# A change to a kernel

A Trainium2 kernel in raw Bass. Each change is traced through the code before it is run; then its result is given, and at the end why.

## The inputs

From the reference program:

~~~python
D_MODEL = 2048
BATCH = 1
SEQ = 256
DEPTH = 1
DEC_BATCH = 8
DEC_SEQ = 1
PAST_LEN = 2048
PAGE_SIZE = 128
HEAD_DIM = 128
H_DN = 8
H_MOBA = 8
W_DN = H_DN * HEAD_DIM
W_MOBA = H_MOBA * HEAD_DIM
W_MIX = W_DN + W_MOBA
CONV_W = 4
CONV_CH = 3 * W_DN
DN_CHUNK = 64
MOBA_BLOCK = 256
MOBA_TOPK = 3
MOBA_Q_CHUNK = 16
N_BUCKETS = 32
MAX_DISTANCE = 128
N_MEM = 256
H_X = 4
W_X = H_X * HEAD_DIM
D_FF = -(-(8 * D_MODEL) // (3 * 256)) * 256
ALPHA = (2 * DEPTH) ** 0.25
BETA_INIT = (8 * DEPTH) ** -0.25
LN_EPS = 1e-5
RMS_EPS = 1e-6
L2_EPS = 1e-6
OFF_ZA = 3 * W_DN
OFF_BA = 4 * W_DN
OFF_AA = OFF_BA + H_DN
OFF_QB = OFF_AA + H_DN
OFF_KB = OFF_QB + W_MOBA
OFF_VB = OFF_KB + W_MOBA
W_IN_COLS = OFF_VB + W_MOBA
kernel_name = 'hybrid_gdn_moba_decoder_step'
~~~

The reference program's inputs, by name, type and shape:

~~~text
x_prompt: float32 [1, 256, 2048]
x_sample: float32 [8, 1, 2048]
cache_k: float32 [1, 160, 128, 8, 128]
cache_v: float32 [1, 160, 128, 8, 128]
cache_mem_k: float32 [1, 8, 256, 4, 128]
cache_mem_v: float32 [1, 8, 256, 4, 128]
state_dn: float32 [1, 8, 8, 128, 128]
state_conv: float32 [1, 8, 3, 3072]
page_table: int32 [8, 16]
mem_prompt: float32 [1, 256, 2048]
w_in: float32 [1, 2048, 7184]
dn_conv_w: float32 [1, 4, 3072]
dn_a_log: float32 [1, 8]
dn_dt_bias: float32 [1, 8]
dn_norm_w: float32 [1, 128]
w_out: float32 [1, 2048, 2048]
rel_bias: float32 [32, 8]
x_wq: float32 [1, 2048, 512]
x_wkv: float32 [1, 2048, 1024]
x_wo: float32 [1, 512, 2048]
ffn_w1: float32 [1, 2048, 11264]
ffn_w2: float32 [1, 5632, 2048]
ln_g: float32 [1, 3, 2048]
ln_b: float32 [1, 3, 2048]
~~~

## The kernel

This version passes the check below. Parts that the changes do not touch are left out, as marked.

~~~python
from contextlib import ExitStack
import math
import numpy as np
import concourse.bass as bass
from concourse import mybir
F32 = mybir.dt.float32
F32R = mybir.dt.float32r
I32 = mybir.dt.int32
U32 = mybir.dt.uint32
ACT = mybir.ActivationFunctionType
ALU = mybir.AluOpType
AXX = mybir.AxisListType.X
ds = bass.ds
# ... lines 14 to 19 left out
H = 8
HX = 4
# ... lines 22 to 26 left out
TOPK = 3
# ... lines 28 to 39 left out
_C = {}
# ... lines 41 to 79 left out
class Steps:
    def __init__(self, sem, names, start=0):
        self.sem, self.start = sem, start
        self.n = len(names)
        self.order = {name: j + 1 for j, name in enumerate(names)}
        assert len(self.order) == self.n, names
    def at(self, name, i=0):
# ... lines 87 to 89 left out
def wait(eng, steps, name, i=0):
    eng.wait_ge(steps.sem, steps.at(name, i))
def build(nc, a, o):
    ctx = ExitStack()
    with ctx:
        def sb(name, shape, dt=F32, stack=ctx):
            return stack.enter_context(nc.sbuf_tensor(name, shape, dt))
        def sem(name):
            return ctx.enter_context(nc.semaphore(name))
# ... lines 99 to 103 left out
        C = sb("C", [P, C_COLS])
        def const(name, rows=P):
            at, w = _C[name]
            return C[0:rows, at:at + w]
# ... lines 108 to 142 left out
        at = 0
        def small(width, rows_=P):
            nonlocal at
            at += width
            return kv_flat[0:rows_, at - width:at]
# ... lines 148 to 162 left out
        assert at <= 8 * T
# ... lines 164 to 176 left out
        def two(index):
            at = 9 * 4 * P + index * 2 * P
            return chain[:, at:at + 2 * P].rearrange("p (w n) -> p w n", n=P)
# ... lines 180 to 182 left out
        def span(room, at, width, rows_=P):
            return room[0:rows_, at:at + width]
# ... lines 185 to 201 left out
        V_SLOT = 2 * TOPK * P
# ... lines 203 to 217 left out
        v_pages = [span(x, at_, V_SLOT).rearrange("p (t n) -> p t n", t=2 * TOPK) for x, at_ in v_rooms]
        pid_row = C[0:1, _C["onehot_p"][0]:_C["onehot_p"][0] + 384].bitcast(I32)
# ... lines 220 to 223 left out
        def state_half(b, half):
            room_, at = s_rooms[b][half]
            return span(room_, at, HALF).rearrange("p (h n) -> p h n", h=4)
# ... lines 227 to 245 left out
        at = 0
        def room(width, rows_=P):
            nonlocal at
            at += width
            return spare[0:rows_, at - width:at]
# ... lines 251 to 257 left out
        assert at <= C_COLS - _C["levels"][0]
# ... lines 259 to 288 left out
            "cv0", "cv1", "cv1a", "cv2", "cv2a"])
        s_pool = steps("s_pool", ["ab0", "neg", "relr"])
        q_pool, q_dve = (steps(f"q_{e}", [name]) for e, name in (("pool", "clear"), ("dve", "spread")))
        a_pe = steps("a_pe", ["norm"])
        a_act = steps("a_act", ["silu_qk", "silu_s", "silu_v", "square", "log", "rsq"])
        a_dve = steps("a_dve", [f"t{k}{s}" for s in range(3) for k in range(4)] + ["smp"])
        a_nrm = steps("a_nrm", ["q", "k"])
        a_pool = steps("a_pool", ["edge"])
        n_act, n_pe, n_dve = (steps(f"n_{e}", names) for e, names in (("act", ["sq", "log", "rsq"]), ("pe", ["sum"]),
                                                                    ("dve", ["q", "k"])))
        se_act = steps("se_act", ["rows0"])
        se_dve = steps("se_dve", ["rows1", "gate", "best", "best_i", "best_f", "picked", "pick", "page_f", "page_i"])
        d_ptab, d_pid, pid_back = sem("d_ptab"), sem("d_pid"), sem("pid_back")
        lv = range(LEVELS)
        b_pe = steps("b_pe", ["gcb", "kk", "kt", "qk", "vt"] + [f"{n}{l}" for l in lv[1:-1] for n in ("t1_", "xt_")] +
                     [f"{n}{LEVELS - 1}" for n in ("t1_", "yt_", "xt_")] + ["kc", "u0", "s1", "u1", "s2", "o", "rms"])
        b_act = steps("b_act", ["egb", "dec", "kcn", "u0", "s1", "u1", "sq", "oc", "log", "rsq"])
        b_dve = steps("b_dve", ["da", "qd", "at0", "rk", "kd", "qkd", "vb", "ct", "t1_0", "x_0", "y_1"] +
                      [n for l in lv[1:-2] for n in (f"t1_{l}", f"x_{l}", f"y_{l + 1}")] +
                      [f"t1_{LEVELS - 2}", f"x_{LEVELS - 2}", f"t1_{LEVELS - 1}", f"y_{LEVELS - 1}", "y_end", "sdec", "sf", "ow"])
        b_mask = steps("b_mask", ["tg"] + [f"cm{l}" for l in lv])
        e_pe = steps("e_pe", ["own", "pt", "pown"])
        e_act = steps("e_act", ["exp", "pt"])
        e_dve = steps("e_dve", ["prod", "last"] + [f"c{n}" for n in range(BLOCKS)] +
                      ["own", "max", "rsum", "norm", "diag", "pown", "pv"])
        e_pool = steps("e_pool", ["zp", "zk"])
        e_out = sem("e_out")
        c_pe = steps("c_pe", ["tv", "sc", "tp", "oo"])
        c_act = steps("c_act", ["tv", "e", "tp"])
# ... lines 318 to 324 stand in the diff
        g_act = steps("g_act", ["r0", "r1"])
        g_dve = steps("g_dve", ["kqp", "clear", "a", "k", "zk", "qk", "gq", "zq", "v0", "v1", "keep", "r0", "r1", "so"])
        w_pe = steps("w_pe", ["turn"])
        w_act = steps("w_act", ["rows"])
        w_dve = steps("w_dve", ["rows", "out"])
        u_out = sem("u_out")
        h_in, h_ub = ([sem(f"{n}{s}") for s in range(2)] for n in ("h_in", "h_ub"))
        h_out = [sem(f"h_out{s}") for s in range(2)]
        h_dve = steps("h_dve", ["g", "k", "s"])
        f_pe = steps("f_pe", ["rms", "read2", "read3"])
        f_act = steps("f_act", ["sq", "log", "rsq", "hi2", "hi3", "hi0", "hi1"])
        f_dve = steps("f_dve", ["ow", "lo2", "oz", "lo3", "lo0", "lo1"])
        k_full = [sem(f"k_full{s}") for s in range(K_RING)]
        k_used = sem("k_used")
        d_resid = sem("d_resid")
        sum_done, sq_made, sq_added = (sem(n) for n in ("sum_done", "sq_made", "sq_added"))
        SUMS, SQUARES = (0, 16, 16, 32), (0, 16, 16, 32)
        q4 = range(4)
        LN_PARTS = [slice(0, 2), slice(2, 4), slice(4, 8), slice(8, 12), slice(12, 14), slice(14, 16)]
        NG = len(LN_PARTS)
        ROUND = (0, None, 1)
        l_pe = steps("l_pe", ["sum", "var"])
        l_act = steps("l_act", ["log", "rstd"] + [f"{n}{g}" for g in range(NG) for n in "ah"])
        l_dve = steps("l_dve", ["mean", "msq", "var", "vmax", "c0", "c1", "n0", "n1", "c2", "n2", "c3", "n3", "c4", "n4", "c5", "n5"])
        l_lo = steps("l_lo", [f"lo{g}" for g in range(NG)])
        xk_full, xv_full = sem("xk_full"), [sem(f"xv_full{g}") for g in range(2)]
        m_act, m_dve = (steps(f"m_{e}", [f"{n}{g}" for g in range(PARTS)]) for e, n in (("act", "h"), ("dve", "l")))
        x_pool = steps("x_pool", ["zero"])
        x_pe = steps("x_pe", ["sc", "ss", "pt", "st", "v0", "out", "v1", "so", "half", "sum", "sq"])
# ... lines 354 to 356 left out
        r_dve = steps("r_dve", ["gb", "l0", "l1", "half", "l2", "l3", "l4", "s1", "s2", "s3", "s4", "sum", "p1", "p2", "p3", "p4", "sq",
# ... lines 358 to 362 left out
        STAGES = {}
# ... lines 364 to 369 left out
        KEY_UNITS = 4 * STAGES["a"][1]
        PAIR_FIRST, PAIR_SPAN = 11, 8
        A_, B_, C_, D_ = 2, 3, 4, 5
        def pair_at(u):
            p, r = divmod(u - PAIR_FIRST, PAIR_SPAN)
# ... lines 375 to 381 left out
        BURST_UNITS = sorted([u for u in range(KEY_UNITS) if u not in (5, 9)] + [18, 26])
        def bursts_at(u):
            return [j for j in range(KEY_UNITS) if BURST_UNITS[j] == u]
        def groups_at(u, end):
            group = 2 * (u - KEY_UNITS - 3) + end - 1
            return (group,) if 0 <= group < 16 else ()
        FIRST_HEAD = KEY_UNITS + 3
        FIRST_Z = KEY_UNITS + 8
        block = ctx.enter_context(nc.Block())
        def load_unit(sp, turn, u, src, nk=KC):
# ... lines 392 to 397 left out
        def lower(eng, turn, u, nk=KC):
            eng.wait_ge(hi_done, turn * 4 + (u + 1))
            eng.wait_ge(raw_used, turn * 4 + (u + 2))
            eng.tensor_tensor(wl[:, u % 2, 0:nk], raw[:, u % 2, 0:nk], wh[:, u % 2, 0:nk].bitcast(F32),
# ... lines 402 to 406 left out
        def products(pe, out, s, w_at, x_hi, x_lo, nk, before=lambda k: None, after=lambda k: None, done=None, order=(),
                     read=None, read_at=()):
            order = tuple(order) or tuple(range(nk))
# ... lines 410 to 427 left out
        def lower_half(eng, turn, u, half):
            part = slice(half * KC // 2, (half + 1) * KC // 2)
            if not half:
                eng.wait_ge(hi_done, turn * 4 + (u + 1))
                eng.wait_ge(raw_used, turn * 4 + (u + 2))
            ins = eng.tensor_tensor(wl[:, u % 2, part], raw[:, u % 2, part], wh[:, u % 2, part].bitcast(F32), ALU.subtract)
            if half:
                ins.then_inc(raw_used, 1)
        def unit_done(eng, turn, u):
            eng.wait_ge(mm_done, turn * 4 + (u + 3))
# ... lines 438 to 444 left out
                last = nc.tensor.matmul(out, wl[:, u % 2, k], xh[:, k], start=False, stop=(k == KC - 1))
                if k == KC - 1:
                    last.then_inc(mm_done, 1)
                if k % 2:
                    between(8 * u + k // 2)
        def w_tile(w, i):
            return w[ds(i, 1)].rearrange("a p k n -> p (a k) n")
        KTAIL = 56 - 24
        def k_slot(m):
            r = m % K_RING
            if r < K_RING - 2:
                return kring[:, r].rearrange("p h t -> p (h t)")
            return sraw[:, (r - (K_RING - 2)) * H * P:(r - (K_RING - 3)) * H * P]
        XH, XL = (lambda k: xh[:, k]), (lambda k: xl[:, k])
        WIDE, FIRST_WIDE = T + 8, 5
        wide_h, wide_l = (x[:].rearrange("p k n -> p (k n)")[:, KC * T - (KC - FIRST_WIDE) * WIDE:KC * T]
                          .rearrange("p (k n) -> p k n", n=WIDE) for x in (xh, xl))
        RH = lambda k: rx[:, 0, k, 0:T + 2] if k < FIRST_WIDE else wide_h[:, k - FIRST_WIDE, 0:T + 2]
        RL = lambda k: rx[:, 1, k, 0:T + 2] if k < FIRST_WIDE else wide_l[:, k - FIRST_WIDE, 0:T + 2]
        RAW_UNITS = 8
        BANKS = [M[:, 2], M[:, 3], M[:, 4], M[:, 5], psum_g[:, 0], psum_g[:, 1], M[:, 2], M[:, 3]]
        def ffn_bank(u, peeled):
            return BANKS[u] if peeled else psum_g[:, u % 2]
        def settle(eng):
            eng.wait_ge(d_const, 16)
        GROUPS = [("w1a", "w2a", 0, 16), ("w1b", "w2b", 16, 16), ("w1c", "w2c", 32, 12)]
        E_OUT = 16 * 3
        END = STAGES["w2c"][0] + STAGES["w2c"][1]
# ... lines 473 to 491 stand in the diff
            turn, n = STAGES["q"]
            sp.wait_ge(raw_used, 1)
            parts = [slice(per * g, per * (g + 1)) for g in range(PARTS)]
            first, second, third = (w_tile(a["w_in_t"], KTAIL + u) for u in range(3))
            for g, part in enumerate(parts):
                end = g == PARTS - 1
                sp.dma_start(x_in[:, part], a["x_t"][:, part]).then_inc(d_x[g], 16)
                sp.dma_start(raw[:, 0, part], first[:, part]).then_inc(raw_full[0] if end else d_w[g], 16)
                sp.dma_start(raw[:, 1, part], second[:, part]).then_inc(raw_full[1] if end else d_v[g], 16)
            for g, part in enumerate(parts):
                wait(sp, s_dve, f"lw{g}")
                sp.dma_start(raw[:, 0, part], third[:, part]).then_inc(raw_full[0] if g == PARTS - 1 else d_y[g], 16)
            sp.dma_start(C[:, 0:P], a["constants"][:, 0:P]).then_inc(d_eye, 16)
            load_unit(sp, turn, 3, w_tile(a["w_in_t"], KTAIL + 3))
            sp.dma_start(C[:, P:], a["constants"][:, P:]).then_inc(d_const, 16)
            sp.dma_start(conv_w[:].rearrange("p j c -> p (j c)"), a["conv_w_t"]).then_inc(d_tabs, 16)
            for g, name in enumerate(("ln_g_t", "ln_b_t")):
                sp.dma_start(ln_gb[:, g].rearrange("p l c -> p (l c)"), a[name]).then_inc(d_tabs, 16)
            sp.dma_start(sc, a["state_conv_t"]).then_inc(d_tabs, 16)
            for r in range(NSAMP):
                sp.dma_start(ptab_i[r * H:(r + 1) * H], a["page_table"][r:r + 1].to_broadcast([H, PAGES])).then_inc(d_ptab, 16)
            k_pages, page_turns = a["cache_k_t"], a["page_turns"]
            def load_pages(j, part=range(4)):
                _, pages = nc.values_load_multi_w_load_instructions(
                    page_turns[j:j + 1], engines={mybir.EngineType.SP}, min_val=0, max_val=k_pages.shape[0] - 1)
                for p in part:
                    m = 4 * j + p
                    sp.wait_ge(k_used, m + 1)
                    sp.dma_start(k_slot(m), k_pages[ds(pages[p], 1)].rearrange("a d n -> d (a n)"))\
                      .then_inc(k_full[m % K_RING], 16)
            for u in range(4, 4 * n):
                load_unit(sp, turn + u // 4, u % 4, w_tile(a["w_in_t"], KTAIL + u))
                half = u - 4
                load_pages(half // 2, range(2 * (half % 2), 2 * (half % 2) + 2))
            turn, n = STAGES["a"]
            def mixer_tile(u):
                i, s = divmod(u, 4)
                if u >= FIRST_Z:
                    return w_tile(a["w_in_t"], 24 + u - FIRST_Z)
                if u >= KEY_UNITS:
                    return w_tile(a["w_in_t"], KTAIL + 16 + u - KEY_UNITS)
                return w_tile(a["w_in_t"], i + (8 * s if s < 3 else KTAIL + 8))
            load_unit(sp, turn, 0, mixer_tile(0))
            for u in range(KEY_UNITS):
                load_unit(sp, turn, u + 1, mixer_tile(u + 1))
                for j in bursts_at(u):
                    if j >= 2:
                        load_pages(j)
            turn_out, n_out = STAGES["out"]
# ... lines 541 to 548 stand in the diff
                        sp.dma_start(state_half(b, s), a["state_dn"][0, b, 4 * s:4 * s + 4].rearrange("h d e -> d h e"))\
                          .then_inc(d_state[b // 4], 16)
            ahead(33)
            ahead(34)
            ahead(35)
            wait(sp, se_dve, "page_i")
            sp.dma_start(pid_scratch, page_i[:, 0:6]).then_inc(d_pid, 16)
            sp.wait_ge(d_pid, 16)
            sp.dma_start(pid_row, pid_scratch.rearrange("r (a n) -> a (r n)", a=1)).then_inc(pid_back, 16)
            sp.wait_ge(pid_back, 16)
            values(0)
            ahead(36)
            values(1)
            ahead(37)
            wait(sp, e_dve, f"c{BLOCKS - 1}")
            values(2)
            ahead(38)
            for group in range(3, 15, 2):
                values(group)
                values(group + 1)
                ahead(39 + (group - 3) // 2)
            values(15)
            wait(sp, b_dve, "ow", 3)
            load_states(0, 4)
            ahead(45)
            sp.wait_ge(s_out, 64)
            sp.wait_ge(v_used, 14)
            load_states(4, 7)
            sp.wait_ge(v_used, 15)
# ... lines 578 to 613 left out
            for g, part in enumerate(LN_PARTS):
# ... lines 615 to 623 left out
        def _(pool):
            nc.gpsimd.memset(ab, 0.0).then_inc(s_pool.sem, 1)
            wait(pool, s_pool, "ab0")
            nc.gpsimd.memset(relb[32:33], NEG).then_inc(s_pool.sem, 1)
            pool.wait_ge(d_small, 64)
            wait(pool, s_pool, "neg")
            nc.gpsimd.tensor_copy(relr, relb[0:32].unsqueeze(1).to_broadcast([32, 8, 8])).then_inc(s_pool.sem, 1)
            nc.gpsimd.memset(qz, 0.0).then_inc(q_pool.sem, 1)
            turn, n = STAGES["a"]
            def over(row, n=4):
                return row.unsqueeze(1).to_broadcast([P, n, P])
            def keep_edge(i):
                pool.wait_ge(psum_free, 4 * (turn + i) + 5)
                nc.gpsimd.tensor_copy(edge[:, i:i + 17:8], pj[:, i:i + 17:8, SEQ - 3:T]).then_inc(a_pool.sem, 1)
            keep_edge(0)
            keep_edge(1)
            wait(pool, s_act, "ghc")
            settle(pool)
            def decays(p):
                if p:
                    wait(pool, b_dve, "ow", p - 1)
                nc.gpsimd.tensor_tensor(tg, over(const("tri")), g_hc[:, 2 * p:2 * p + 2].rearrange("p h c -> p (h c)")
                                        .unsqueeze(2).to_broadcast([P, 4, P]), ALU.mult).then_inc(b_mask.sem, 1)
            def level(p, l):
                if l == 0:
                    wait(pool, b_dve, "at0", p)
                elif l == 1:
                    wait(pool, b_dve, "ct", p)
                else:
                    wait(pool, b_pe, f"t1_{l - 1}", p)
                mask = C[:, _C["levels"][0] + l * P:_C["levels"][0] + (l + 1) * P]
                nc.gpsimd.tensor_tensor(cm, at0, over(mask), ALU.mult).then_inc(b_mask.sem, 1)
# ... lines 656 to 663 stand in the diff
                for l in lv:
                    level(p, l)
                keep_edge(2 * p + 3)
                store_state(p)
            pool.wait_ge(k_used, K_RING + NSAMP * PAGES)
            nc.gpsimd.memset(zp_flat, 0.0).then_inc(e_pool.sem, 1)
            pool.wait_ge(psum_free, 4 * turn + KEY_UNITS + 2)
            pool.dma_start(o["kv"][:, 0:8], kv[:, 0:8]).then_inc(e_out, 16)
            pool.wait_ge(pid_back, 16)
            values(0)
# ... lines 674 to 682 stand in the diff
            pool.wait_ge(v_used, 14)
            nc.gpsimd.memset(zk, 0.0).then_inc(e_pool.sem, 1)
            for s in range(2):
                pool.wait_ge(d_state[s], 16 * 8)
            pool.wait_ge(psum_free, 4 * turn + FIRST_Z + 2)
            wait(pool, a_pool, "edge", STAGES["a"][1] - 1)
            pool.dma_start(o["kv"][:, 8:16], kv[:, 8:16]).then_inc(e_out, 16)
            pool.dma_start(o["edge"], edge[:]).then_inc(e_out, 16)
            pool.dma_start(o["conv_kept"], a["state_conv"][0, :, 1:3]).then_inc(conv_kept, 16)
            mix_room_free(pool)
            pool.dma_start(mem_in[:], a["mem_t"]).then_inc(d_mem, 16)
            nc.gpsimd.memset(xqz, 0.0).then_inc(x_pool.sem, 1)
            for b in range(NSAMP):
                wait(pool, m_act, f"h{b // 2}")
                pool.dma_start(xk[:, b], a["mem_k_t"][b]).then_inc(xk_full, 16)
            wait(pool, x_pe, "ss")
            for b in range(NSAMP):
                pool.dma_start(xv(b), a["mem_v_t"][b]).then_inc(xv_full[b // 4], 16)
            wait(pool, x_act, "mv")
            wait(pool, x_dve, "mv")
            for name, tile in (("mem_k", mem_k), ("mem_v", mem_v)):
                pool.dma_start(o[name], tile[:]).then_inc(mem_out, 16)
            def load_state(b):
                s = b % 2
                pool.dma_start(state[:, s], a["state_dn"][0, b].rearrange("h d e -> d h e")).then_inc(h_in[s], 16)
                pool.dma_start(ub[:, s].rearrange("p h n -> p (h n)"),
                               bass.AP(u_scratch.tensor, b * H * P, [[0, P], [1, H * P]])).then_inc(h_ub[s], 16)
            wait(pool, x_pe, "v1")
            pool.wait_ge(mem_out, 32)
# ... lines 712 to 722 left out
        def _(act):
# ... lines 724 to 793 left out
            def project(u):
# ... lines 795 to 798 left out
                if u == KEY_UNITS + 4:
# ... lines 800 to 810 left out
                if u >= KEY_UNITS:
                    to = kv[:, H + u - KEY_UNITS]
# ... lines 813 to 843 left out
                wait(act, b_pe, "u0", p)
                nc.scalar.mul(kcn, halves(A_), -1.0).then_inc(b_act.sem, 1)
                nc.scalar.copy(uu_c[:, 0], halves(A_, 1)).then_inc(b_act.sem, 1)
            def first_state(p):
                wait(act, b_pe, "s1", p)
                nc.scalar.copy(s1, halves(B_)).then_inc(b_act.sem, 1)
            def second_chunk(p):
                wait(act, b_pe, "u1", p)
                nc.scalar.copy(uu_c[:, 1], halves(C_)).then_inc(b_act.sem, 1)
            def outputs(p):
                wait(act, b_pe, "o", p)
                nc.scalar.activation(flat4(at0), M[:, A_], ACT.Square).then_inc(b_act.sem, 1)
                nc.scalar.copy(flat4(oc), M[:, A_]).then_inc(b_act.sem, 1)
            def output_norms(p):
                wait(act, b_pe, "rms", p)
                act.preload_act_table_set("natural_log_exp_and_others")
                nc.scalar.activation(flat4(t1), M[:, C_], ACT.Ln, bias=RMS_EPS, scale=1.0 / P).then_inc(b_act.sem, 1)
                wait(act, b_act, "log", p)
                nc.scalar.activation(flat4(t1), flat4(t1), ACT.Exp, scale=-0.5).then_inc(b_act.sem, 1)
            def value_rows(j):
                wait(act, c_pe, "tv", j)
                nc.scalar.copy(vk_rows.rearrange("p w n -> p (w n)"), M[:, D_, 0:256]).then_inc(c_act.sem, 1)
            def exps(j):
                wait(act, c_dve, "mx", j)
                nc.scalar.activation(att_p[:, 0:P], M[:, 1, 0:P], ACT.Exp, bias=astat[:, 0, 0:1], accum_out=astat[:, 1, 0:1])
                nc.scalar.activation(att_p[:, P:3 * P], M[:, 1, P:3 * P], ACT.Exp, bias=astat[:, 0, 1:2],
                                     accum_out=astat[:, 1, 1:2]).then_inc(c_act.sem, 1)
            def turned(j):
                wait(act, c_pe, "tp", j)
# ... lines 873 to 878 stand in the diff
                j = u - FIRST_HEAD
                if u == KEY_UNITS:
                    act.wait_ge(k_used, K_RING + NSAMP * PAGES)
                    nc.scalar.copy(sraw[0:64, 0:1024].rearrange("p (g n) -> p g n", g=2), M[0:64, 0:2]).then_inc(se_act.sem, 1)
                    load_slope(0)
                    load_slope(1)
                elif u == KEY_UNITS + 1:
                    wait(act, a_act, "silu_s", n - 1)
                    nc.scalar.activation(smp_rs, smp[:, 0:16], ACT.Square).then_inc(n_act.sem, 1)
                elif u == KEY_UNITS + 2:
                    wait(act, n_pe, "sum")
                    nc.scalar.activation(smp_rs.rearrange("p c b -> p (c b)"), M[:, 1, 0:P], ACT.Ln, bias=L2_EPS).then_inc(n_act.sem, 1)
                    wait(act, n_act, "log")
                    nc.scalar.activation(smp_rs, smp_rs, ACT.Exp, scale=-0.5).then_inc(n_act.sem, 1)
                elif u == KEY_UNITS + 3:
                    wait(act, e_pe, "pown")
                    nc.scalar.copy(pt.rearrange("p t n -> p (t n)"), M[:, 0, 0:384]).then_inc(e_act.sem, 1)
                if 0 <= j - 1 < H:
                    turned(j - 1)
                if r == 0:
                    decays(p)
                elif r == 5:
                    first_state(p)
                elif r == 6:
                    outputs(p)
                if 0 <= j < H:
                    value_rows(j)
                if u in (UNITS - 4, UNITS - 3):
                    s = u - (UNITS - 4)
# ... lines 908 to 912 left out
                if u == KEY_UNITS + 11:
                    act.wait_ge(v_used, 16)
                    wait(act, g_dve, "clear")
                    for g in range(2):
                        ins = nc.scalar.copy(v_rows[32 * g:32 * g + 8].rearrange("p s n -> p (s n)"),
                                             M[32 * g:32 * g + 8, 0, 0:256])
                    ins.then_inc(w_act.sem, 1)
                elif u == UNITS - 1:
                    wait(act, f_pe, "rms")
                    act.preload_act_table_set("natural_log_exp_and_others")
                    nc.scalar.activation(f_tmp[:, 1].rearrange("p h b -> p (h b)"), M[:, 4, 256:320], ACT.Ln, bias=RMS_EPS,
                                         scale=1.0 / P).then_inc(f_act.sem, 1)
                    wait(act, f_act, "log")
                    nc.scalar.activation(f_tmp[:, 1], f_tmp[:, 1], ACT.Exp, scale=-0.5).then_inc(f_act.sem, 1)
                    act.preload_act_table(ACT.Silu)
                    wait(act, w_dve, "out")
                    for g in range(2):
                        wait(act, f_pe, f"read{2 + g}")
                        nc.scalar.copy(xh[:, 8 + 4 * g:12 + 4 * g], qb[:, 4 * g:4 * g + 4]).then_inc(f_act.sem, 1)
                if u == UNITS - 2:
                    wait(act, g_dve, "so")
                    nc.scalar.activation(f_tmp[:, 0], so, ACT.Square).then_inc(f_act.sem, 1)
                project(u)
                if r == 4:
                    first_chunk(p)
                elif r == 5:
                    second_chunk(p)
                elif r == 6:
                    output_norms(p)
                i = u // 4 - 1
                if 0 <= i < n and u % 4 == 0:
# ... lines 944 to 954 stand in the diff
            wait(act, z_dve, "oz", H - 1)
            wait(act, f_dve, "oz")
            for g in range(2):
                nc.scalar.copy(xh[:, 4 * g:4 * g + 4], pj[:, 4 * g:4 * g + 4]).then_inc(f_act.sem, 1)
            def square(i, turn, u, m):
                act.wait_ge(psum_free, 4 * turn + u + 3)
                if u >= 2:
                    act.wait_ge(sq_added, SUMS[i] + u)
                nc.scalar.activation(xt[:, u % 2], m, ACT.Square).then_inc(sq_made, 1)
            def layer_norm(i, before={}, after={}):
                r = ROUND[i]
                wait(act, l_dve, "vmax", r)
                nc.scalar.activation(rstd[:], rstd[:], ACT.Ln, bias=LN_EPS).then_inc(l_act.sem, 1)
                wait(act, l_act, "log", r)
                nc.scalar.activation(rstd[:], rstd[:], ACT.Exp, scale=-0.5).then_inc(l_act.sem, 1)
                for g, part in enumerate(LN_PARTS):
                    if g in before:
                        before[g]()
                    wait(act, l_dve, f"n{g}", r)
                    for k in range(part.start, part.stop):
                        ins = nc.scalar.activation(xf[:, k], xf[:, k], ACT.Identity, bias=ln_gb[:, 1, i, k:k + 1],
                                                   scale=ln_gb[:, 0, i, k:k + 1])
                    if i == 2:
                        ins.then_inc(y_ready, 1)
                        continue
                    ins.then_inc(l_act.sem, 1)
                    wait(act, l_act, f"a{g}", r)
                    nc.scalar.copy(xh[:, part], xf[:, part]).then_inc(l_act.sem, 1)
# ... lines 983 to 1057 left out
            wait(act, r_dve, "half")
# ... lines 1059 to 1092 left out
            for s1_, s2_, first, nk in GROUPS:
# ... lines 1094 to 1104 left out
                if not last:
                    with act.Fori(0, n) as i:
                        for u in range(4):
                            upper_next(act, i + turn, u)
                            if s2_ == "w2a":
                                m = xf[:, ds(i * 4 + u, 1)].rearrange("p a n -> p (a n)")
                                act.wait_ge(scl_done, i * 4 + (u + 1))
                                nc.scalar.activation(m, m, ACT.Identity, bias=ln_gb[:, 1, 1, ds(i * 4 + u, 1)],
                                                     scale=ln_gb[:, 0, 1, ds(i * 4 + u, 1)]).then_inc(aff_done, 1)
                                act.wait_ge(aff_done, i * 4 + (u + 1))
                                nc.scalar.copy(xh[:, ds(i * 4 + u, 1)].rearrange("p a n -> p (a n)"), m).then_inc(up_done, 1)
# ... lines 1116 to 1130 left out
        def _(dve):
# ... lines 1132 to 1206 left out
            for b in range(NSAMP):
                at = b * H * 32 + (b % 4) * H
                ins = nc.vector.tensor_copy(qz_flat[:, at:at + 33 * 7 + 1:33], qb[:, :, SEQ + b])
# ... lines 1210 to 1233 left out
            def delta(p, s):
# ... lines 1235 to 1270 left out
                elif 5 <= s < 5 + 2 * LEVELS:
                    l, xy = divmod(s - 5, 2)
# ... lines 1273 to 1333 left out
            def pick_pages():
                wait(dve, se_dve, "picked")
                wait(dve, s_act, "ptab")
                for half in range(2):
                    last = nc.vector.tensor_tensor(
                        pick_page[:, :, half], picked[:],
                        ptab[:].rearrange("p (n s) -> p s n", s=2)[:, half:half + 1].to_broadcast([64, TOPK, BLOCKS]), ALU.mult)
# ... lines 1341 to 1352 left out
            def own_products():
                dve.wait_ge(psum_free, 4 * turn + KEY_UNITS + 2)
# ... lines 1355 to 1360 left out
            def gather_blocks(first, last):
                for n_ in range(first, last):
                    block_n = sraw[0:64, 256 * n_:256 * (n_ + 1)]
                    if n_:
                        wait(dve, e_dve, f"c{n_ - 1}")
                    for j in range(TOPK):
                        dst = probs[:, 256 * j:256 * (j + 1)]
                        if n_ == 0:
                            ins = nc.vector.tensor_scalar(dst, block_n, picked[:, j, 0:1], None, ALU.mult)
                        else:
                            ins = nc.vector.scalar_tensor_tensor(dst, block_n, picked[:, j, n_:n_ + 1], dst, ALU.mult, ALU.add)
# ... lines 1372 to 1454 left out
            for u in range(UNITS):
# ... lines 1456 to 1461 left out
                if u == KEY_UNITS + 3:
# ... lines 1463 to 1469 left out
                if u == KEY_UNITS:
# ... lines 1471 to 1475 left out
                if u == KEY_UNITS + 3:
                    spread(0)
                    nc.vector.tensor_copy(pown.rearrange("p b h -> p (b h)"), M[:, 0, 384:448]).then_inc(e_dve.sem, 1)
                elif 0 < u - KEY_UNITS - 3 < NSAMP:
                    spread(u - KEY_UNITS - 3)
                step(2)
                i, c = divmod(u, 4)
# ... lines 1483 to 1488 left out
                if u == KEY_UNITS:
# ... lines 1490 to 1494 left out
                elif u == KEY_UNITS + 1:
                    gather_blocks(3, 6)
                elif u == KEY_UNITS + 2:
                    gather_blocks(6, BLOCKS)
                    largest()
                elif u == KEY_UNITS + 5:
                    sample_scales()
                    sample_products()
                elif u == KEY_UNITS + 9:
# ... lines 1504 to 1506 left out
                elif u == KEY_UNITS + 10:
# ... lines 1508 to 1510 left out
                elif u == KEY_UNITS + 11:
# ... lines 1512 to 1551 left out
            def layer_norm(i, between={}):
                at = lambda name: between[name]() if name in between else None
# ... lines 1554 to 1557 left out
                at("msq")
# ... lines 1559 to 1564 left out
                def centre(g):
                    x = xf[:, LN_PARTS[g]]
                    nc.vector.tensor_tensor(x, x, mean[:].unsqueeze(1).to_broadcast([P, x.shape[1], T]),
                                            ALU.subtract).then_inc(l_dve.sem, 1)
                def scale(g):
                    x = xf[:, LN_PARTS[g]]
                    wait(dve, l_dve, f"c{g}", ROUND[i])
                    nc.vector.tensor_tensor(x, x, rstd[:].unsqueeze(1).to_broadcast([P, x.shape[1], T]),
# ... lines 1573 to 1583 left out
                at("n1")
                if i == 0:
# ... lines 1586 to 1589 left out
                    at("n2")
# ... lines 1591 to 1593 left out
                    at("n3")
# ... lines 1595 to 1598 left out
                    at("n5")
# ... lines 1600 to 1695 left out
            for u in range(3):
# ... lines 1697 to 1700 left out
                for at_, banks in (((4 * u, M[:, 0:4, 0:T]),) if u % 2 == 0 else
                                   ((4 * u, M[:, 4:6, 0:T]), (4 * u + 2, psum_g[:, :, 0:T]))):
                    dst = xf[:, at_:at_ + banks.shape[1]]
# ... lines 1704 to 1706 left out
            wait(dve, x_pe, "half")
# ... lines 1708 to 1735 left out
            def gated_pair(u, unit_, pair, j):
                half = (u // 2) % 2
# ... lines 1738 to 1740 left out
                nc.vector.scalar_tensor_tensor(gu[:, half], tw[:, 1], wgb[:, u, 1:2], sg[:], ALU.add, ALU.mult).then_inc(gu_done, 1)
                dve.wait_ge(gu_done, pair + 1)
                nc.vector.tensor_scalar(gh[:, ds(j, 1)].rearrange("p a n -> p (a n)"), gu[:, half], 1.0, None,
                                        ALU.mult).then_inc(gh_done, 1)
                dve.wait_ge(gh_done, pair + 1)
                nc.vector.tensor_tensor(gl[:, ds(j, 1)].rearrange("p a n -> p (a n)"), gu[:, half],
                                        gh[:, ds(j, 1)].bitcast(F32).rearrange("p a n -> p (a n)"),
                                        ALU.subtract).then_inc(gl_done, 1)
            wait(dve, r_dve, "half")
# ... lines 1750 to 1788 left out
            def gate_unit(turn, u, at, first, half, j):
                unit_done(dve, turn, u)
                dve.wait_ge(psum_free, at + (u + 2))
                dve.wait_ge(gl_done, j + (first + 1))
                nc.vector.tensor_tensor(gu[:, half], sg[:], psum_g[:, 1, 0:T], ALU.mult).then_inc(psum_free, 1)
                dve.wait_ge(psum_free, at + (u + 3))
                nc.vector.tensor_scalar(gh[:, ds(j, 1)].rearrange("p a n -> p (a n)"), gu[:, half], 1.0, None,
                                        ALU.mult).then_inc(gh_done, 1)
                dve.wait_ge(gh_done, j + (first + 1))
                nc.vector.tensor_tensor(gl[:, ds(j, 1)].rearrange("p a n -> p (a n)"), gu[:, half],
                                        gh[:, ds(j, 1)].bitcast(F32).rearrange("p a n -> p (a n)"),
                                        ALU.subtract).then_inc(gl_done, 1)
            def per_head(which, b):
                return keep[:, which, ds(b, 1)].rearrange("p a h -> p (a h)").unsqueeze(2).to_broadcast([P, H, P])
            for s1_, s2_, first, nk in GROUPS:
# ... lines 1804 to 1843 left out
                if not last:
                    with dve.Fori(0, n) as i:
                        for u in range(4):
                            m = xf[:, ds(i * 4 + u, 1)].rearrange("p a n -> p (a n)")
# ... lines 1848 to 1851 left out
                            onto_residual(i, u, m, KC, chunk=ds(i * 4 + u, 1))
# ... lines 1853 to 1859 left out
        def _(pe):
# ... lines 1861 to 1912 left out
            def score(i, u):
# ... lines 1914 to 1916 left out
                pages = [16 * i + 4 * u + p for p in range(4)]
                for m in pages:
                    pe.wait_ge(k_full[m % K_RING], 16 * (m // K_RING + 1))
                for h in range(H):
                    for p, m in enumerate(pages):
# ... lines 1922 to 1931 left out
            def delta(p, s):
# ... lines 1933 to 1936 left out
                def col(bank, w, at=0):
                    return M[:, bank, at + w * P:at + (w + 1) * P]
                def own(kind, w):
                    return pj[:, 8 * kind + 2 * p + w // 2, (w % 2) * P:(w % 2 + 1) * P]
# ... lines 1941 to 1959 left out
                elif 5 <= s < 5 + 2 * LEVELS:
                    l, xy = divmod(s - 5, 2)
# ... lines 1962 to 2000 left out
            def value_turn(j):
                pe.wait_ge(psum_free, 4 * turn + KEY_UNITS + j + 3)
                if j == 0:
                    wait(pe, a_act, "log", 7)
                else:
                    wait(pe, c_dve, "oo", j - 1)
                for t in range(2):
                    last = nc.tensor.transpose(M[:, D_, t * P:(t + 1) * P], kv[:, H + j, t * P:(t + 1) * P], ident)
                last.then_inc(c_pe.sem, 1)
            def head_scores(j):
                pe.wait_ge(slope_in[j % 2], 16 * (j // 2 + 1))
                if j == 0:
                    wait(pe, n_act, "log")
                for t in range(2):
                    out = M[:, 1, P * t:P * t + P * (t + 1)]
                    nc.tensor.matmul(out, qb[:, j, t * P:(t + 1) * P], kv[:, j, 0:P * (t + 1)], start=True, stop=False)
                    last = nc.tensor.matmul(out, const("flip"), slope[:, j % 2, P * (1 - t):SEQ], start=False, stop=True)
                last.then_inc(c_pe.sem, 1)
            def head_turn(j):
                wait(pe, c_dve, "pr", j)
                for w in range(3):
                    last = nc.tensor.transpose(M[:, 1, w * P:(w + 1) * P], att_p[:, w * P:(w + 1) * P], ident)
                last.then_inc(c_pe.sem, 1)
            def head_values(j):
                wait(pe, c_act, "tp", j)
                nc.tensor.matmul(M[:, D_, 256:256 + P], vk_rows[:, 0], att_pt[:, 0], start=True, stop=True)
                nc.tensor.matmul(M[:, D_, 256 + P:512], vk_rows[:, 0], att_pt[:, 1], start=True, stop=False)
                nc.tensor.matmul(M[:, D_, 256 + P:512], vk_rows[:, 1], att_pt[:, 2], start=False, stop=True).then_inc(c_pe.sem, 1)
            def page_values(group):
                b, half = divmod(group, 2)
# ... lines 2031 to 2038 stand in the diff
                                                zp[:, t, 4 * half + g, 7 - b:15 - b], v_pages[4 * (group % 3) + g][:, t],
                                                start=(group == 0 and t == 0), stop=(group == 15 and t == 5),
                                                skip_group_check=True)
                last.then_inc(v_used, 1)
            def state_rows(s):
                pe.wait_ge(d_state[s], 16 * 8)
                if s == 0:
                    wait(pe, g_dve, "keep")
                for h in range(H):
                    for g in range(4):
                        b = 4 * s + g
                        nc.tensor.matmul(M[32 * g:32 * g + 16, 2 + s, 0:P], zk[:, b, h], state_half(b, h // 4)[:, h % 4],
                                         start=(h == 0), stop=False, skip_group_check=True)
                for g in range(4):
                    last = nc.tensor.matmul(M[32 * g:32 * g + 16, 2 + s, 0:P], vz[:, 4 * s + g], ident, start=False, stop=True,
                                            skip_group_check=True)
                last.then_inc(g_pe.sem, 1)
            def beside(u, k):
                j = u - FIRST_HEAD
                p, r = pair_at(u)
                if k % 4 == 3 and 0 <= r < 7:
                    delta(p, 4 * r + k // 4)
                if k == 3 and 0 <= j - 1 < H:
                    head_turn(j - 1)
                elif k == 6 and 0 <= j - 1 < H:
                    head_values(j - 1)
                if k == 1:
                    if u == KEY_UNITS + 1:
# ... lines 2067 to 2071 left out
                    elif u == KEY_UNITS + 2:
# ... lines 2073 to 2082 left out
                elif k == 7:
                    for group in groups_at(u, 0):
                        page_values(group)
                elif k == 9:
                    if u == KEY_UNITS + 3:
# ... lines 2088 to 2095 left out
                    if u == KEY_UNITS + 10:
# ... lines 2097 to 2114 left out
            def behind(u):
# ... lines 2116 to 2119 left out
                for group in groups_at(u, 1):
                    page_values(group)
            mixed = tuple(range(8, KC)) + tuple(range(8))
# ... lines 2123 to 2131 left out
            def gathered(i, sums, squares):
                pe.wait_ge(sum_done, SUMS[i + 1])
                for j, x in enumerate(sums):
                    nc.tensor.matmul(M[:, 0, 0:T], ones, x, start=(j == 0), stop=False)
                pe.wait_ge(sq_added, SUMS[i + 1])
                for j, x in enumerate(squares):
# ... lines 2138 to 2179 left out
            for bh in range(2):
                for h in range(HX):
                    for g in range(4):
                        b = 4 * bh + g
                        at = (b * HX + h) * 32
                        last = nc.tensor.matmul(M[32 * g:32 * g + 32, 4, 0:N_MEM], xqz[:, at:at + 32], xk[:, b, h],
# ... lines 2186 to 2199 left out
            def values(bh):
                pe.wait_ge(xv_full[bh], 16 * 4)
                for h in range(HX):
                    for t in range(2):
                        for g in range(4):
                            b = 4 * bh + g
                            last = nc.tensor.matmul(M[32 * g:32 * g + 8, 4, 0:P], xpz[:, t, b, h], xv(b)[:, t, h],
                                                    start=(bh == 0 and h == 0 and t == 0),
                                                    stop=(bh == 1 and h == HX - 1 and t == 1), skip_group_check=True)
                last.then_inc(x_pe.sem, 1)
# ... lines 2210 to 2224 left out
            values(0)
# ... lines 2226 to 2233 left out
            values(1)
# ... lines 2235 to 2257 left out
            for u in range(RAW_UNITS):
                pe.wait_ge(raw_used, turn * 4 + (u + 3))
                if u == 2:
                    wait(pe, r_dve, "half")
# ... lines 2262 to 2292 left out
_PLAIN = ["cache_v", "state_dn", "state_conv", "page_table", "dn_a_log",
# ... lines 2294 to 2297 left out
def tiles_of(w, width=P):
    rows, cols = w.shape
    return np.ascontiguousarray(w.reshape(rows // P, P, cols // width, width).transpose(2, 1, 0, 3))
def features_first(x):
    return np.ascontiguousarray(x.T.reshape(-1, P, x.shape[0]).transpose(1, 0, 2))
# ... lines 2303 to 2337 left out
def kernel(**inputs):
# ... lines 2339 to 2342 left out
    for name, x in arrays.items():
        a[name] = nc.dram_tensor(name, x.shape, mybir.dt.from_np(x.dtype), kind="ExternalInput").ap()
    o = {name: nc.dram_tensor("out_" + name, shape, F32, kind="ExternalOutput").ap() for name, shape in _OUT}
# ... lines 2346 to 2348 left out
~~~

## The check

Each version is built for the chip and then run in the instruction-level simulator with its race detector on. The run must end, and the outputs must be finite and agree with the reference within bounds. A version can fail by a data race, a semaphore race, a deadlock, NaN or inf, wrong values, a read of memory that it has not written, or a refusal by the build. The simulator fills memory that was never written with NaN and refuses most reads of bytes that still belong to an earlier tile.

## Change 1, to the kernel above

~~~diff
--- before.py
+++ after.py
@@ -318,7 +318,7 @@
         c_dve = steps("c_dve", ["mx", "rc", "pr", "oo"])
         z_act, z_dve = (steps(f"z_{e}", [name]) for e, name in (("act", "z"), ("dve", "oz")))
         slope_in = [sem(f"slope_in{s}") for s in range(2)]
-        v_full = [sem(f"v_full{s}") for s in range(12)]
+        v_full = {by: [sem(f"v_full_{by}{s}") for s in range(3)] for by in ("sp", "act", "pool")}
         v_used, v_spread = sem("v_used"), sem("v_spread")
         d_state = [sem(f"d_state{s}") for s in range(2)]
         g_pe = steps("g_pe", ["kq", "rows0", "rows1", "turn"])
@@ -473,19 +473,19 @@
         def mix_room_free(eng):
             wait(eng, f_dve, "lo1")
             eng.wait_ge(e_out, E_OUT)
-        def load_values(eng, kind, group, heads):
+        def load_values(eng, kind, by, group, share):
             b, half = divmod(group, 2)
-            at = (b * H + heads[0]) * 6
+            at = (b * H + 4 * half) * 6
             _, pages = nc.values_load_multi_w_load_instructions(
-                pid_row[:, at:at + 6 * len(heads)], engines={kind}, min_val=0, max_val=a["cache_v"].shape[1] - 1,
+                pid_row[:, at + share.start:at + share.stop], engines={kind}, min_val=0, max_val=a["cache_v"].shape[1] - 1,
                 skip_runtime_bounds_check_because="each value is an entry of the page table")
             if group >= 3:
                 eng.wait_ge(v_used, group - 2)
-            for n_, h in enumerate(heads):
-                s = 4 * (group % 3) + h % 4
-                for t in range(6):
-                    eng.dma_start(v_pages[s][:, t], a["cache_v"][0, ds(pages[6 * n_ + t], 1), :, h].rearrange("a t d -> t (a d)"))\
-                       .then_inc(v_full[s], 16)
+            for n_, page in zip(share, pages):
+                h, t = divmod(n_, 6)
+                s = 4 * (group % 3) + h
+                eng.dma_start(v_pages[s][:, t], a["cache_v"][0, ds(page, 1), :, 4 * half + h].rearrange("a t d -> t (a d)"))\
+                   .then_inc(v_full[by][group % 3], 16)
         @block.sync
         def _(sp):
             per = KC // PARTS
@@ -541,8 +541,7 @@
             def ahead(u):
                 load_unit(sp, turn, u, mixer_tile(u) if u < UNITS else w_tile(a["w_out_t"], u - UNITS))
             def values(group):
-                half = group % 2
-                load_values(sp, mybir.EngineType.SP, group, (4 * half, 4 * half + 1))
+                load_values(sp, mybir.EngineType.SP, "sp", group, range(0, 10))
             def load_states(first, last):
                 for b in range(first, last):
                     for s in range(2):
@@ -656,8 +655,8 @@
             def store_state(p):
                 wait(pool, b_dve, "sf", p)
                 pool.dma_start(o["dn_prompt"][0, 0, 2 * p:2 * p + 2].rearrange("h d e -> d h e"), sf).then_inc(s_out, 16)
-            def values(group, heads=(2, 3)):
-                load_values(pool, mybir.EngineType.Pool, group, tuple(4 * (group % 2) + h for h in heads))
+            def values(group, share=range(14, 24)):
+                load_values(pool, mybir.EngineType.Pool, "pool", group, share)
             for p in range(3):
                 decays(p)
                 keep_edge(2 * p + 2)
@@ -674,9 +673,9 @@
             decays(3)
             values(1)
             wait(pool, e_dve, f"c{BLOCKS - 1}")
-            values(2, (2,))
+            values(2, range(14, 18))
             wait(pool, e_pe, "pown")
-            values(2, (3,))
+            values(2, range(18, 24))
             for group in range(3, 16):
                 values(group)
             store_state(3)
@@ -873,6 +872,8 @@
                 nc.scalar.copy(att_pt.rearrange("p w n -> p (w n)"), M[:, 1, 0:384]).then_inc(c_act.sem, 1)
             def load_slope(j):
                 act.dma_start(slope[:, j % 2], bass.AP(gr_scratch.tensor, j * OHW, [[1, P], [1, SEQ]])).then_inc(slope_in[j % 2], 16)
+            def values(group):
+                load_values(act, mybir.EngineType.Activation, "act", group, range(10, 14))
             for u in range(UNITS):
                 upper(act, turn, u + 1)
                 p, r = pair_at(u)
@@ -944,11 +945,20 @@
                     convolved(i)
                 elif 0 <= i < n and u % 4 == 1:
                     norms(i)
+                if u == KEY_UNITS + 1:
+                    act.wait_ge(pid_back, 16)
+                    values(0)
+                    values(1)
                 if u == KEY_UNITS + 2:
                     wait(act, e_dve, "max")
                     nc.scalar.activation(probs, probs, ACT.Exp, bias=pstat[:, 0:1], accum_out=pstat[:, 1:2]).then_inc(e_act.sem, 1)
+                    values(2)
+                if 0 <= j and 2 * j + 3 < 16:
+                    values(2 * j + 3)
                 if 0 <= j < H:
                     exps(j)
+                    if 2 * j + 4 < 16:
+                        values(2 * j + 4)
                     if j + 2 < H:
                         load_slope(j + 2)
             unit_done(act, turn, UNITS - 1)
@@ -2031,8 +2041,8 @@
                 pe.wait_ge(v_spread, b + 1)
                 if group == 0:
                     wait(pe, e_dve, "pown")
-                for g in range(4):
-                    pe.wait_ge(v_full[4 * (group % 3) + g], 96 * (group // 3 + 1))
+                for by, count in (("sp", 160), ("act", 64), ("pool", 160)):
+                    pe.wait_ge(v_full[by][group % 3], count * (group // 3 + 1))
                 for t in range(6):
                     for g in range(4):
                         last = nc.tensor.matmul(M[32 * g:32 * g + 8, 0, half * P:(half + 1) * P],
~~~

### Trace

1. The diff, hunk by hunk.
- `v_full` changes from 12 per-slot semaphores to 9: three issuers ("sp", "act", "pool") by `group % 3`.
- `load_values` takes `by` and `share`, a range of the 24 (head, page) pairs of a group, and increments `v_full[by][group % 3]`.
- SP takes pairs 0..9 of each group.
- Pool takes pairs 14..23. Its group 2 is split into 14..17 and 18..23.
- ACT gains `values(group)` over pairs 10..13.
- ACT calls it at `KEY_UNITS + 1` (groups 0, 1), at `KEY_UNITS + 2` (group 2), and then at each head unit: `2 * j + 3` before `exps(j)` and `2 * j + 4` after it.
- PE waits for 160, 64 and 160 per round instead of 96 per slot.

2. Coverage of the pairs. `h, t = divmod(n_, 6)`. SP 0..9 gives h=0 t=0..5 and h=1 t=0..3. ACT 10..13 gives h=1 t=4,5 and h=2 t=0,1. Pool 14..23 gives h=2 t=2..5 and h=3 t=0..5. Together these are 24 distinct pairs. The page row starts at `(b * H + 4 * half) * 6`. For group 15, b=7 and half=1, so at=360 and the last index is 383, inside the 384 columns of `pid_row`. The source head `4 * half + h` matches the old one. Every tile that PE reads is written.

3. Semaphore counts. Can a wait be met by the wrong increments? SP issues 10 DMAs of 16, which is 160. ACT issues 4, which is 64. Pool issues 10, which is 160, and its group 2 is 4 + 6 = 10. Group 3 reuses index 0 and every issuer first waits `v_used >= 1`, which follows PE's full wait for group 0. PE then waits for 320, 128 and 320. For group 15 the round is 6: 960, 384 and 960. The Trainium skill says only the full sum of increments means all data has landed. Here each wait asks for the full sum of every DMA in flight on that semaphore, so this closes.

4. Rooms of the first three groups. ACT writes slots 1, 2 (group 0) and 5, 6 (group 1) after `pid_back`. It has also passed `k_used >= K_RING + NSAMP * PAGES` at `KEY_UNITS`. Pool used to fill slot 6 after `decays(3)`, which waits `b_dve` "ow" of pair 2. Does slot 6 lie in a room that pair 2 still uses? `v_rooms` is in the left-out lines 203 to 217, so this stays open. For group 2, ACT writes slots 9 and 10 after `e_dve` "max", which lies behind `c{BLOCKS - 1}` in the `e_dve` order. Slot 11, the one Pool guards with "pown", is not touched by ACT.

5. ACT's wait for `pid_back` at `KEY_UNITS + 1`. SP sends the ids after `ahead(35)` and `page_i`. By then ACT has issued `upper` for unit `KEY_UNITS + 2` and `project` for `KEY_UNITS + 1`. The place where DVE calls `pick_pages` is left out, so no cycle can be shown here from the printed lines.

6. When PE consumes the groups. `groups_at(u, end)` is `2 * (u - KEY_UNITS - 3) + end - 1`, and `FIRST_HEAD = KEY_UNITS + 3`. At FIRST_HEAD, end 0 gives -1 (none) and end 1 gives 0, so group 0 runs in `behind(FIRST_HEAD)`. At FIRST_HEAD + 1, end 0 gives 1, run in `beside` at `k == 7`. Group 2 follows in `behind(FIRST_HEAD + 1)`. Each `page_values` adds 1 to `v_used`.

7. ACT's first head trip, u = FIRST_HEAD, j = 0. The call before `exps(0)` is `values(3)`, which waits `v_used >= 1`. That needs group 0 in `behind(FIRST_HEAD)`. The inputs visible for it are ACT's earlier pt copy, the spread, "pown" and group 0's loads. ACT's `value_rows(0)` and `project` for this unit come earlier in its order. The printed lines show no need for `exps(0)` before group 0, so this wait can be met, though ACT is held back.

8. The call after `exps(0)`. The condition `2 * j + 4 < 16` gives 4, so `values(4)` runs. In `load_values`, `group >= 3` gives `eng.wait_ge(v_used, 2)`. The second increment comes from group 1, at `k == 7` of PE unit FIRST_HEAD + 1. What does PE need before that point? In the same `beside`, with j = 1:
- at `k == 3`, `head_turn(0)` waits `c_dve` "pr" 0. This needs `exps(0)`, already issued, so it passes.
- at `k == 6`, `head_values(0)` starts with `wait(pe, c_act, "tp", 0)`.

The "tp" increment is the copy into `att_pt` in `turned(0)`. ACT calls it through `if 0 <= j - 1 < H: turned(j - 1)`, which for head 0 sits in ACT's trip FIRST_HEAD + 1, after the whole trip FIRST_HEAD. ACT is still at the wait inside `values(4)`.

9. The cycle. ACT waits for `v_used` 2; PE raises it at k=7; PE stops at k=6 for `c_act` tp 0; ACT raises that only after `values(4)`. Could another increment meet either side? `c_act` has three steps per head: "tv", "e", "tp". At the stop it holds 2 for head 0 and the wait asks for 3. The next "tv" would also come from ACT, in the next trip. `v_used` has one printed source, `page_values`, and PE has run only group 0. Neither side has a way out.

10. Could k=7 be visited before k=6? `products` defaults to `tuple(range(nk))`. The `mixed` order also visits 6 before 7 within its second range. The hook's call lines are left out, but both orders that appear keep 6 ahead of 7. Queue position cannot help ACT either, since the Trainium skill's PSUM page gives ScalarE a strict FIFO, and the DMA page puts a DMA's semaphore wait on the issuing sequencer before dispatch.

11. A later trip has the same shape: at j = 3, `values(10)` waits `v_used >= 8`, which is group 7 at k=7 of the unit after, behind `head_values(3)`. SP and Pool make the same waits but produce nothing for the head pipeline, so only ACT's copy closes a loop.

12. Weighing. Coverage and counts are sound. An early write into a room still in use is possible but rests on unseen lines. The loop of step 9 holds on every schedule and is met in the first head unit. The forecast is a hang, with ACT at `v_used >= 2` and PE at `c_act` "tp" of head 0.

Verdict before the run: it deadlocks (chance of passing: 4 in 100).

### Result

The version deadlocked.

~~~text
DeadlockException: Deadlock detected!
simulate(): machine quiescent with 23 timeline(s) still parked — deadlock:
  Core 0: PE waits for ACT, ACT waits for PE.
  The program has branches, so an instruction said to be still to come may never run.
  Core 0: PE is stuck at I-14107 (Matmult, kernel.py:2036): c_act (Sem158) is 2 and must be >= 3. ACT I-6491 (TensorCopy, kernel.py:872) would add 1, but comes 11 instructions after I-19618, where ACT is stuck; 21 more instructions would add to it.
  Core 0: ACT is stuck at I-19618 (FusedRegOps, just before kernel.py:487): v_used (Sem173) is 1 and must be >= 2. PE I-14140 (Matmult, kernel.py:2048) would add 1, but comes 31 instructions after I-14107, where PE is stuck; 14 more instructions would add to it.
  Core 0: PL is stuck at I-19482 (FusedRegOps, just before kernel.py:487): v_used (Sem173) is 1 and must be >= 2. PE I-14140 (Matmult, kernel.py:20
~~~

## Trying a fix

Step 9, repeated by step 11: PE holds at c_act 2 of 3, ACT at v_used 1 of 2 in `values(4)`; the Pool line is cut. ACT must ask for even group `2 * j + 4` only after `turned(j)`, hence one head trip later.

~~~diff
--- before.py
+++ after.py
@@ -954,10 +954,8 @@
                     nc.scalar.activation(probs, probs, ACT.Exp, bias=pstat[:, 0:1], accum_out=pstat[:, 1:2]).then_inc(e_act.sem, 1)
                     values(2)
-                if 0 <= j and 2 * j + 3 < 16:
-                    values(2 * j + 3)
                 if 0 <= j < H:
                     exps(j)
-                    if 2 * j + 4 < 16:
-                        values(2 * j + 4)
+                    for group in range(max(3, 2 * j + 2), min(16, 2 * j + 4)):
+                        values(group)
                     if j + 2 < H:
                         load_slope(j + 2)
~~~

Trip `j` now asks for `v_used` `2 * j` and `2 * j + 1`, after both `turned(j - 1)` and `exps(j)`. PE can reach each without a later ACT step. Groups 3 to 15 each occur once, so the counts of 64 hold. The remaining risk is a race of ACT's early loads into slots 5 and 6, whose rooms are left out, or a hidden wait in `behind`. A pass is more likely than not. Chance of passing: 70 in 100.

The patched version passed the check.

The pass confirms that the cycle is gone, with the loads still split over three queues. The patched version was not run on a chip. The patch cures the fault by asking for each even group from 4 on one head trip later, and gives up that earlier issue. The two counts named for trip `j` hold for `j` from 1 to 6: trip 0 asks only for 1, and trip 7 asks for none. Putting the odd group behind `exps(j)` was not tested alone. That PE needs no later ACT step inside `behind` rested in part on left-out lines.

## Why change 1 failed

The code decides this case: one in-order queue waits for a count that another queue reaches only after an increment standing later on the first queue. Before the change, SP and Pool issued all the page loads, so a `v_used` wait never stood ahead of `turned` on ACT's queue.

A chip would hang too: the waits are real, and the Trainium skill's debugging page lists unsatisfiable semaphore waits as a cause of hangs.

The trace in hindsight. The forecast before the run was right, and steps 8 and 9 decided it. One clause is false: step 11 says that SP produces nothing for the head pipeline, but SP's queue also carries the weight loads of later units, such as `ahead(39)` behind `values(4)`. Its conclusion stands, since the message's cycle is between ACT and PE alone and SP's order is the same in the patched version. Steps 4 and 5 rested on left-out lines: the rooms behind `v_rooms`, and where `pick_pages` is called. The result settles step 5, since group 0 had been used and ACT was already past `pid_back`. Step 4's early write into slot 6 stands unchanged in the patched version, so the simulator found no race there. Step 10 left the hook's call unseen, and the message confirms that PE met the k=6 wait first.

To carry over. When a wait, such as the slot-reuse wait of a DMA, moves onto another in-order queue, find the instruction that meets it, and check that neither that instruction nor anything ahead of it needs, directly or through other queues, an increment placed after the wait on the wait's own queue.
